# A change to a kernel

A Trainium2 kernel in raw Bass. Each change is traced through the code before it is run; then its result is given, and at the end why.

## The inputs

From the reference program:

~~~python
D_MODEL = 1024
BATCH = 1
SEQ = 512
DEPTH = 1
DEC_BATCH = 1
DEC_SEQ = 1024
PAST_LEN = 128
GRID_W = 64
HEAD_DIM = 64
N_Q_HEADS = 8
N_KV_HEADS = 2
Q_PER_KV = N_Q_HEADS // N_KV_HEADS
ATTN_WIDTH = N_Q_HEADS * HEAD_DIM
KV_WIDTH = N_KV_HEADS * HEAD_DIM
POOL_WINDOWS = (2, 4, 8, 16)
N_POOL_GROUPS = len(POOL_WINDOWS)
POOL_WIDTH = D_MODEL - ATTN_WIDTH
POOL_GROUP_DIM = POOL_WIDTH // N_POOL_GROUPS
MIX_WIDTH = ATTN_WIDTH + POOL_WIDTH
IN_WIDTH = ATTN_WIDTH + 2 * KV_WIDTH + POOL_WIDTH
D_FF = 4 * D_MODEL
Q_BLOCK = 128
ROPE_THETA = 10000.0
EPS = 1e-6
kernel_name = "hymba_attn_pool_encoder"
_drawn_inputs = setup_inputs
def setup_inputs(seed: int = 0) -> dict:
    key = jax.random.key(seed)
    ks = jax.random.split(key, 13)
    f32 = jnp.float32
    def nrm(k, shape, scale):
        return jax.random.normal(k, shape, f32) * scale
    return {
        "x_prompt": nrm(ks[0], (BATCH, SEQ, D_MODEL), 1.0),
        "x_sample": nrm(ks[1], (DEC_BATCH, DEC_SEQ, D_MODEL), 1.0),
        "norm1_g": 1.0 + nrm(ks[2], (DEPTH, D_MODEL), 0.05),
        "w_in": nrm(ks[3], (DEPTH, D_MODEL, IN_WIDTH), D_MODEL ** -0.5),
        "q_norm_g": 1.0 + nrm(ks[4], (DEPTH, HEAD_DIM), 0.05),
        "k_norm_g": 1.0 + nrm(ks[5], (DEPTH, HEAD_DIM), 0.05),
        "w_pool": nrm(ks[6], (DEPTH, N_POOL_GROUPS, POOL_GROUP_DIM, POOL_GROUP_DIM), POOL_GROUP_DIM ** -0.5),
        "pool_scale": 1.0 + nrm(ks[7], (DEPTH, POOL_WIDTH), 0.1),
        "w_out": nrm(ks[8], (DEPTH, MIX_WIDTH, D_MODEL), MIX_WIDTH ** -0.5),
        "norm2_g": 1.0 + nrm(ks[9], (DEPTH, D_MODEL), 0.05),
        "w_up": nrm(ks[10], (DEPTH, D_MODEL, D_FF), D_MODEL ** -0.5),
        "w_down": nrm(ks[11], (DEPTH, D_FF, D_MODEL), D_FF ** -0.5),
    }
def setup_inputs(seed=0):
    import zlib
    import numpy as np
    out = dict(_drawn_inputs(seed))
    spreads = {}
    factors = {'q_norm_g': 8.0, 'k_norm_g': 8.0}
    for name, (base, spread) in spreads.items():
        noise = np.random.default_rng([zlib.crc32(name.encode()), seed]).standard_normal(out[name].shape)
        drawn = base * np.exp(spread * noise) if base else spread * noise
        out[name] = __import__('jax').numpy.asarray(drawn.astype(out[name].dtype))
    for name, factor in factors.items():
        out[name] = (out[name] * factor).astype(out[name].dtype)
    return out
~~~

## The kernel

This version passes the check below. Parts that the changes do not touch are left out, as marked.

~~~python
from contextlib import ExitStack
import numpy as np
import concourse.bass as bass
from concourse import mybir
ALU = mybir.AluOpType
ACT = mybir.ActivationFunctionType
AX = mybir.AxisListType
F32 = mybir.dt.float32
F32R = mybir.dt.float32r
P = 128
D = 1024
KT = D // P
HEAD = 64
NQ, NKV = 8, 2
NQK = NQ + NKV
ATT = NQ * HEAD
QKW = NQK * HEAD
QKVW = ATT + 2 * NKV * HEAD
GROUPS = 4
WINDOWS = (2, 4, 8, 16)
INW = QKVW + GROUPS * P
SEQ_P, SEQ_S = 512, 1024
T = SEQ_P + SEQ_S
TT = T // P
NB = T // 512
FF = 4 * D
FC = 256
FT = FC // P
NCH = FF // FC
PAD = 8
WINDOW_STEPS = 2 * sum(g + 2 for g in range(GROUPS))
EPS = 1e-6
SCALE = HEAD ** -0.5
THETA = 10000.0
GRID_W = 64
SEQS = ((0, SEQ_P), (SEQ_P, SEQ_S))
UP0 = (0, SEQ_P + 2 * PAD)
UPW = T + 4 * PAD
def hybrid_layer(nc, x, g1, w_in, gqk, w_pool, pool_scale, w_out, g2, w_up, w_down,
                 ident_d, rope_d, edge_d, y):
    with ExitStack() as ctx:
        def sem(name):
            return ctx.enter_context(nc.semaphore(name))
        def at(name, off, shape, dt=F32):
            return nc.alloc_sbuf_tensor_at(name, [P] + shape, dt, offset=BASE + off)
        BASE = 640
# ... lines 47 to 61 left out
        M = 1536
        X = M
# ... lines 64 to 73 left out
        R = X + 24576 + 4 * GROUPS * UPW
        QT = at("QT", R, [5, T])
        wraw = at("wraw", R, [KT, INW])
        V = at("V", R + 30720, [TT, NKV, 2 * HEAD], F32R)
        S = R + 43008
# ... lines 79 to 82 left out
        W = S + 114688
# ... lines 84 to 87 left out
        KA = at("KA", S, [NKV, T], F32R)
        KB = at("KB", S + 12288, [NKV, T], F32R)
        prob = at("prob", S + 24576, [2, 4, 1024])
        pThi = at("pThi", S + 57344, [4, 512], F32R)
        pTlo = at("pTlo", S + 65536, [4, 512], F32R)
        Qs = at("Qs", S + 73728, [4, 512], F32R)
        Vg = at("Vg", S + 81920, [SEQ_S // P, 2 * HEAD], F32R)
        o_full = at("o_full", S + 86016, [2, 512])
# ... lines 96 to 107 left out
        C = R2 + 65536
# ... lines 109 to 124 left out
        ps = ctx.enter_context(nc.psum_tensor("ps", [P, 8, 512], F32))
# ... lines 126 to 139 left out
        rsx_done = sem("rsx_done")
        xs_done = sem("xs_done")
        xT_done = sem("xT_done")
        hT_hi = sem("hT_hi")
        hT_lo = sem("hT_lo")
        qkv_done = sem("qkv_done")
        u_done = sem("u_done")
        u_saved = sem("u_saved")
        qk_copied = sem("qk_copied")
        qk_squared = sem("qk_squared")
        v_hi = sem("v_hi")
        v_lo = sem("v_lo")
        qk_summed = sem("qk_summed")
        msqk_done = sem("msqk_done")
        rsqk_done = sem("rsqk_done")
        qn_done = sem("qn_done")
        qg_done = sem("qg_done")
        cos_done = sem("cos_done")
        sin_done = sem("sin_done")
        rope_done = sem("rope_done")
        qkT_done = sem("qkT_done")
        qkT_saved = sem("qkT_saved")
        win_step = sem("win_step")
        win_done = sem("win_done")
        win_edge = sem("win_edge")
        k_hi = sem("k_hi")
        k_lo = sem("k_lo")
        k_dup = [sem("k_dup0"), sem("k_dup1")]
        vg_done = sem("vg_done")
        q_hi = sem("q_hi")
        q_lo = sem("q_lo")
        s_done = sem("s_done")
        max_done = sem("max_done")
        exp_done = sem("exp_done")
        inv_done = sem("inv_done")
        norm_done = sem("norm_done")
        pT_done = sem("pT_done")
        pT_hi = sem("pT_hi")
        pT_lo = sem("pT_lo")
        pv_done = sem("pv_done")
        o_copied = sem("o_copied")
        o_moved = [sem("o_moved0"), sem("o_moved1")]
        o_saved = sem("o_saved")
        wp_in = sem("wp_in")
        wp_hi = sem("wp_hi")
        wp_lo = sem("wp_lo")
        d_hi = sem("d_hi")
        d_lo = sem("d_lo")
        z_done = sem("z_done")
        z_act = sem("z_act")
        z_dve = sem("z_dve")
        wo_in = sem("wo_in")
        wo_hi = sem("wo_hi")
        wo_lo = sem("wo_lo")
        g2_in = sem("g2_in")
        x2_in = [sem(f"x2_in{i}") for i in range(2)]
        c_hi = sem("c_hi")
        c_lo = sem("c_lo")
        out_done = sem("out_done")
        x2_done = sem("x2_done")
        x2_stored = [sem(f"x2_stored{i}") for i in range(2)]
# ... lines 201 to 223 left out
        STEPS, GRP = 8, 4
        class Seq:
            def __init__(self, n):
                self.n = n
                self.start, self.len = SEQS[n]
                self.per = 1 if n == 0 else 4
                self.tiles = 1024 // self.len
                self.halves = 2 if n == 0 else 1
                self.kts = self.len // P
            def job(self, pair, idx):
                return NQ // 2 * self.n + pair * self.per + idx
            def turn(self, pair, idx, k):
                return self.job(pair, idx) * STEPS + k
            def group(self, pair, idx, u):
                return self.job(pair, idx) * GRP + u
            def out(self, pair, idx, half):
                return NQ * self.n + pair * self.per * self.halves + idx + half * (self.n == 0)
            def parity(self, pair, idx):
                return (idx if self.n else pair) % 2
            def half_of(self, idx, k):
                return idx % 2 if self.n else k // self.kts
        seqs = [Seq(0), Seq(1)]
        OUTS = NQ + 2 * NQ
        GROUPS_ALL = seqs[1].group(NQ // 2, 0, 0)
        def pair_kv(pair):
            return pair // (NQ // 2 // NKV)
        def later_job(s, pair, idx, ahead):
            pair, idx = pair + (idx + ahead) // s.per, (idx + ahead) % s.per
            if isinstance(pair, int) and pair >= NQ // 2:
                if s.n == 1:
                    return None
                over = (pair - NQ // 2) * s.per + idx
                return seqs[1], over // seqs[1].per, over % seqs[1].per
            return s, pair, idx
        def scored_in(s, pair, idx, k):
            if k % 2 == 0:
                return None
            later = later_job(s, pair, idx, 1 if k == 1 else 2)
            return later and (*later, (k // 2 + 3) % GRP)
        def transposed_in(s, pair, idx, k):
            if k + 2 < STEPS:
                return s, pair, idx, k + 2
            later = later_job(s, pair, idx, 1)
            return later and (*later, k + 2 - STEPS)
        def exped_in(s, pair, idx, k):
            if k % 2 == 0:
                return None
            later = later_job(s, pair, idx, 1 if k < 4 else 2)
            return later and (*later, (k // 2 + 2) % GRP)
        def inverted_in(s, pair, idx, k):
            if k % 2:
                return None
            if k:
                return exped_in(s, pair, idx, k - 1)
            later = later_job(s, pair, idx, 1)
            return later and (*later, 1)
        def q_split_in(s, pair, idx, k):
            later = later_job(s, pair, idx, 3)
            if later and (k == 4 or (k == 6 and later[0].halves == 2)):
                return (*later, (k - 4) // 2)
            return None
        def z_saver(m):
            return (z_act, m // 3 + 1) if m % 3 == 0 else (z_dve, m - m // 3)
        def unit_columns(m):
            g, b = m // NB, m % NB
            s = min(b, 1)
            return g, b, pool_pos(s) + b * 512 - SEQS[s][0]
        def pool_pos(s):
            return UP0[s] + PAD
        @block.sync
        def _(sp):
# ... lines 295 to 305 left out
            def load_x(t, i):
                sp.wait_ge(xs_done, t - 1)
                sp.dma_start(xin[:, i], x[bass.ds(t * P, P)]).then_inc(x_in[i], 16)
            def load_rope(t, i):
                sp.wait_ge(cos_done, t - 1)
                sp.wait_ge(sin_done, t - 1)
                sp.dma_start(rope[:, i], rope_d[bass.ds(t, 1)].rearrange("a p c h -> (a p) c h")
                             ).then_inc(rope_in[i], 16)
            load_x(2, 0)
# ... lines 315 to 332 left out
            sp.dma_start(woraw[:], w_out.rearrange("(k p) n -> p k n", p=P)).then_inc(wo_in, 16)
            def move_out(s, pair, idx, half):
                n = s.out(pair, idx, half)
                a, b = half * 64, (1 - half) * 64
                sp.wait_ge(o_copied, n + 1)
                sp.dma_start(o_part[a:a + 64], o_full[b:b + 64, half]).then_inc(o_moved[half], 16)
            for pair in range(NQ // 2):
                for half in range(2):
                    move_out(seqs[0], pair, 0, half)
            with sp.Fori(0, NQ // 2 - 1) as pair:
                for idx in range(4):
                    move_out(seqs[1], pair, idx, idx % 2)
            for idx in range(4):
                if idx == 2:
                    sp.wait_ge(s_done, seqs[1].group(NQ // 2, 0, 0))
                    sp.dma_start(wp_raw[:], w_pool.rearrange("g c e -> c g e")).then_inc(wp_in, 16)
                move_out(seqs[1], NQ // 2 - 1, idx, idx % 2)
            sp.wait_ge(z_done, GROUPS * NB)
            sp.dma_start(g2b[:], g2.partition_broadcast(P)).then_inc(g2_in, 16)
# ... lines 352 to 356 left out
            with sp.Fori(0, TT // 2 - 1) as h:
                t = h * 2
                for i in range(2):
                    sp.wait_ge(x2_done, t + i + 1)
                    sp.dma_start(y[bass.ds((t + i) * P, P)], x2in[:, i]).then_inc(x2_stored[i], 16)
                for i in range(2):
                    sp.wait_ge(x2_stored[i], t * 8 + 16)
                    sp.wait_ge(xs2_done, t + i + 1)
                    sp.dma_start(x2in[:, i], x[bass.ds((t + i + 2) * P, P)]).then_inc(x2_in[i], 16)
            for i in range(2):
                sp.wait_ge(x2_done, TT - 1 + i)
# ... lines 368 to 376 left out
            with sp.Fori(1, NCH) as c:
                sp.wait_ge(wu_hi, c)
                sp.wait_ge(wu_lo, c)
                sp.dma_start(wuraw[:], w_up[bass.ds(c, 1)].rearrange("a p k f -> (a p) k f")).then_inc(wu_in, 16)
                sp.wait_ge(wd_hi, c)
                sp.wait_ge(wd_lo, c)
                sp.dma_start(wdraw[:], w_down[bass.ds(c * FC, FC)].rearrange("(f p) n -> p f n", p=P)
                             ).then_inc(wd_in, 16)
            for b in range(NB):
# ... lines 386 to 390 left out
        def _(pe):
            def three(out, w_hi, w_lo, m_hi, m_lo, start, stop):
                pe.matmul(out, w_hi, m_hi, start=start, stop=False)
                pe.matmul(out, w_hi, m_lo, start=False, stop=False)
                return pe.matmul(out, w_lo, m_hi, start=False, stop=stop)
            def transpose_x(t):
                pe.wait_ge(xs_done, t + 1)
                pe.wait_ge(hT_lo, t)
                for k in range(KT):
                    mm = pe.transpose(psw[:, k * P:(k + 1) * P], xs[:, k * P:(k + 1) * P], ident[:])
                mm.then_inc(xT_done, 1)
            def project_qkv(t, i):
                buf, tok = i // 2, (i % 2) * P
                pe.wait_ge(hT_lo, t + 1)
                pe.wait_ge(qk_copied, t)
                pe.wait_ge(v_lo, t)
                for out, c0, c1 in ((ps[:, 2, :], 0, 512), (ps[:, 3, 0:QKVW - 512], 512, QKVW)):
                    for k in range(KT):
                        if i == 0 and c0 == 0:
                            pe.wait_ge(wi_lo, k + 1)
                        mm = three(out, hThi[:, buf, k, tok:tok + P], hTlo[:, buf, k, tok:tok + P],
                                   wihi[:, k, c0:c1], wilo[:, k, c0:c1], k == 0, k == KT - 1)
                mm.then_inc(qkv_done, 1)
            def project_u(p, buf):
                pe.wait_ge(u_saved, p)
                for g in range(GROUPS):
                    c0 = QKVW + g * P
                    for k in range(KT):
                        mm = three(ps[:, 4 + g // 2, (g % 2) * 256:(g % 2) * 256 + 256],
                                   wihi[:, k, c0:c0 + P], wilo[:, k, c0:c0 + P],
                                   hThi[:, buf, k, :], hTlo[:, buf, k, :], k == 0, k == KT - 1)
                mm.then_inc(u_done, 1)
            def transpose_qk(t, i):
                pe.wait_ge(rope_done, t + 1)
                pe.wait_ge(qkT_saved, t)
                for j in range(5):
                    mm = pe.transpose(psw[:, 3072 + j * P:3072 + (j + 1) * P],
                                      roped[:, i % 2, 2 * j:2 * j + 2].rearrange("p h d -> p (h d)"), ident[:])
                mm.then_inc(qkT_done, 1)
            def project_block(n, last):
                for i in range(4):
                    t = n * 4 + i
                    project_qkv(t, i)
                    if not (last and i >= 2):
                        transpose_x(t + 2)
                    if i % 2:
                        project_u(n * 2 + i // 2, i // 2)
                        transpose_qk(t - 1, i - 1)
                        transpose_qk(t, i)
            pe.wait_ge(const_in, 5 * 16)
            transpose_x(0)
            transpose_x(1)
            with pe.Fori(0, NB - 1) as n:
                project_block(n, False)
            project_block(NB - 1, True)
            def scores(s, pair, idx, u):
                g = s.group(pair, idx, u)
                half = u // 2 if s.n == 0 else 0
                if u % (GRP // s.halves) == 0:
                    pe.wait_ge(q_lo, s.out(pair, idx, half) + 1)
                pe.wait_ge(k_dup[s.n], 64)
                if not isinstance(g, int) or g >= 2:
                    pe.wait_ge(exp_done, g - 1)
                kv = pair_kv(pair)
                for h in range(2):
                    qt = u if s.n else 2 * (u % 2) + h
                    key0 = s.start + h * 512 * s.n
                    out = ps[:, 2 * (u % 2) + h]
                    q = Qs[:, 2 * s.parity(pair, idx) + half, qt * P:(qt + 1) * P]
                    pe.matmul(out, q, KA[:, bass.ds(kv, 1), key0:key0 + 512].rearrange("p a c -> p (a c)"),
                              start=True, stop=False)
                    mm = pe.matmul(out, q, KB[:, bass.ds(kv, 1), key0:key0 + 512].rearrange("p a c -> p (a c)"),
                                   start=False, stop=True)
                mm.then_inc(s_done, 1)
            def transpose_p(s, pair, idx, k):
                half = s.half_of(idx, k) if s.n == 0 else 0
                if k % s.kts == 0:
                    pe.wait_ge(norm_done, s.group(pair, idx, (half + 1) * GRP // s.halves))
                if k < 2 and not (s.n == 0 and pair == 0):
                    pe.wait_ge(pT_lo, s.turn(pair, idx, k) - 1)
                for qt in range(4):
                    u, c0 = (qt, 0) if s.n else (2 * half + qt // 2, (qt % 2) * 512)
                    c0 += (k % s.kts) * P
                    mm = pe.transpose(ps[:, 4 + k % 3, qt * P:(qt + 1) * P],
                                      prob[:, s.parity(pair, idx), u, c0:c0 + P], ident[:])
                mm.then_inc(pT_done, 1)
            def values(s, pair, idx, k):
                kt = k % s.kts
                if kt == 0:
                    n = s.out(pair, idx, s.half_of(idx, k) if s.n == 0 else 0)
                    if not isinstance(n, int) or n > 0:
                        pe.wait_ge(o_copied, n)
                if s.n and idx == 0 and k % 4 == 0:
                    pe.wait_ge(vg_done, 2 * pair + 1 + k // 4)
                pe.wait_ge(pT_lo, s.turn(pair, idx, k) + 1)
                v = Vg[:, kt] if s.n else V[:, kt, pair_kv(pair)]
                pe.matmul(ps[:, 7], v, pThi[:, k % 4], start=(kt == 0), stop=False)
                pe.matmul(ps[:, 7], v, pTlo[:, k % 4], start=False, stop=(kt == s.kts - 1)
                          ).then_inc(pv_done, 1)
            def attend(s, pair):
                for idx in range(s.per):
                    for k in range(STEPS):
                        if transposed_in(s, pair, idx, k):
                            transpose_p(*transposed_in(s, pair, idx, k))
                        if scored_in(s, pair, idx, k):
                            scores(*scored_in(s, pair, idx, k))
                        values(s, pair, idx, k)
            for u in range(GRP):
                scores(seqs[0], 0, 0, u)
            scores(seqs[0], 1, 0, 0)
# ... lines 501 to 503 left out
            scores(seqs[0], 1, 0, 2)
            for pair in range(NQ // 2):
                attend(seqs[0], pair)
            with pe.Fori(0, NQ // 2 - 1) as pair:
                attend(seqs[1], pair)
            attend(seqs[1], NQ // 2 - 1)
            pe.wait_ge(wp_lo, 1)
            for m in range(GROUPS * NB):
# ... lines 512 to 517 left out
            def project_out(t, i):
                pe.wait_ge(c_lo, t + 1)
                if not isinstance(t, int) or t >= 2:
                    pe.wait_ge(x2_done, t - 1)
                for h in range(2):
                    for k in range(KT):
                        mm = three(ps[:, 2 * i + h], chi[:, i, k], clo[:, i, k],
                                   wohi[:, k, h * 512:(h + 1) * 512], wolo[:, k, h * 512:(h + 1) * 512],
                                   k == 0, k == KT - 1)
                mm.then_inc(out_done, 1)
            def transpose_x2(t):
                pe.wait_ge(xs2_done, t + 1)
                pe.wait_ge(h2_lo, t)
                for k in range(KT):
                    mm = pe.transpose(psw[:, 2048 + k * P:2048 + (k + 1) * P], xs2[:, k * P:(k + 1) * P], ident[:])
                mm.then_inc(xT2_done, 1)
# ... lines 534 to 572 left out
            def mlp_chunk(c):
                up_block(c, 0)
                up_block(c, 1)
                down_block(c, 0)
                up_block(c, 2)
                down_block(c, 1)
                down_block(c, 2)
# ... lines 580 to 583 left out
        def _(act):
            def copy(out, in_, **kw):
                return act.activation(out, in_, ACT.Copy, **kw)
            def square_x(t, i):
                act.wait_ge(x_in[i], 16 * (t // 2) + 16)
                act.wait_ge(msx_done, t)
                act.wait_ge(ssx_done, t)
                act.activation(junk[:], xin[:, i], ACT.Square, accum_out=ssx[:]).then_inc(ssx_done, 1)
            def split_hT(t, i):
                act.wait_ge(xT_done, t + 1)
                copy(hThi[:, i // 2, :, (i % 2) * P:(i % 2) * P + P],
                     psw[:, 0:D].rearrange("p (k c) -> p k c", k=KT)).then_inc(hT_hi, 1)
            def split_wi(k):
                act.wait_ge(w_in_in[k], 16)
                copy(wihi[:, k], wraw[:, k]).then_inc(wi_hi, 1)
# ... lines 599 to 637 left out
            def split_k(seg):
                c0, n = SEQS[seg]
                for kv in range(NKV):
                    a = kv * 64
                    ins = copy(KA[a:a + 64, kv, c0:c0 + n], QT[a:a + 64, 4, c0:c0 + n])
                ins.then_inc(k_hi, 1)
            act.wait_ge(qkT_saved, TT)
            act.wait_ge(u_done, TT // 2)
            split_k(0)
            def split_q(s, pair, idx, unit):
                j = s.job(pair, idx)
                half = s.half_of(idx, unit * s.kts)
                a, c0 = half * 64, s.start + idx // 2 * 512
                if not isinstance(j, int) or j >= 2:
                    act.wait_ge(s_done, GRP * (j - 1))
                copy(Qs[a:a + 64, 2 * s.parity(pair, idx) + unit], QT[a:a + 64, bass.ds(pair, 1), c0:c0 + 512]
                     .rearrange("p a c -> p (a c)")).then_inc(q_hi, 1)
            def exps(s, pair, idx, u):
                act.wait_ge(max_done, s.group(pair, idx, u) + 1)
                b = s.parity(pair, idx)
                for h in range(s.tiles):
                    c0, q = h * s.len, u * s.tiles + h
                    ins = act.activation(prob[:, b, u, c0:c0 + s.len],
                                         psw[:, (u % 2) * 1024 + c0:(u % 2) * 1024 + c0 + s.len],
                                         ACT.Exp, bias=nmax[:, b, q:q + 1], accum_out=rsum[:, b, q:q + 1])
                ins.then_inc(exp_done, 1)
            def split_p(s, pair, idx, k):
                act.wait_ge(pT_done, s.turn(pair, idx, k) + 1)
                copy(pThi[:, k % 4], ps[:, 4 + k % 3]).then_inc(pT_hi, 1)
            def copy_out(s, pair, idx, half):
                n = s.out(pair, idx, half * (s.n == 0))
                last = s.kts * (half + 1) if s.n == 0 else STEPS
                act.wait_ge(pv_done, s.turn(pair, idx, last))
                if not isinstance(n, int) or n >= 2:
                    act.wait_ge(o_saved, n - 1)
                copy(o_full[:, half], ps[:, 7]).then_inc(o_copied, 1)
            def attend(s, pair):
                for idx in range(s.per):
                    for k in range(STEPS):
                        if transposed_in(s, pair, idx, k):
                            split_p(*transposed_in(s, pair, idx, k))
                        if exped_in(s, pair, idx, k):
                            exps(*exped_in(s, pair, idx, k))
                        if q_split_in(s, pair, idx, k):
                            split_q(*q_split_in(s, pair, idx, k))
                        if k % s.kts == s.kts - 1:
                            copy_out(s, pair, idx, s.half_of(idx, k))
            for unit in range(2):
                split_q(seqs[0], 0, 0, unit)
            for u in range(GRP):
                exps(seqs[0], 0, 0, u)
                if u < 2:
                    split_q(seqs[0], 1, 0, u)
            split_q(seqs[0], 2, 0, 0)
            exps(seqs[0], 1, 0, 0)
            split_p(seqs[0], 0, 0, 0)
            split_q(seqs[0], 2, 0, 1)
            split_p(seqs[0], 0, 0, 1)
            exps(seqs[0], 1, 0, 1)
            split_k(1)
            for pair in range(NQ // 2):
                attend(seqs[0], pair)
            with act.Fori(0, NQ // 2 - 1) as pair:
                attend(seqs[1], pair)
            attend(seqs[1], NQ // 2 - 1)
            act.wait_ge(wp_in, 16)
            copy(wphi[:], wp_raw[:]).then_inc(wp_hi, 1)
            def split_d(m):
                g, b, c0 = unit_columns(m)
                if m >= 2:
                    act.wait_ge(z_done, m - 1)
                copy(dhi[:, m % 2], up[:, g, c0:c0 + 512]).then_inc(d_hi, 1)
            act.wait_ge(win_step, WINDOW_STEPS)
            act.wait_ge(o_saved, OUTS)
            act.wait_ge(wo_in, 16)
# ... lines 713 to 723 left out
            def split_c(t, i):
                if not isinstance(t, int) or t >= 2:
                    act.wait_ge(out_done, t - 1)
                copy(chi[:, i], concat[:, :, bass.ds(t * P, P)]).then_inc(c_hi, 1)
            def square_x2(t, i):
                act.wait_ge(x2_done, t + 1)
                act.wait_ge(ms2_done, t)
                act.wait_ge(ss2_done, t)
                act.activation(psw[:, 3072:4096], x2in[:, i], ACT.Square, accum_out=ssx[:]).then_inc(ss2_done, 1)
            def split_h2(t):
                act.wait_ge(xT2_done, t + 1)
                copy(h2hi[:, :, bass.ds(t * P, P)], psw[:, 2048:3072].rearrange("p (k c) -> p k c", k=KT)
                     ).then_inc(h2_hi, 1)
            def split_wu(c):
                act.wait_ge(wu_in, 16 * c + 16)
                act.wait_ge(up_done, FT * NB * c)
                copy(wuhi[:], wuraw[:]).then_inc(wu_hi, 1)
# ... lines 741 to 755 left out
            def hidden(c, b):
                for f in range(FT):
                    n = (c * NB + b) * FT + f
                    act.wait_ge(up_done, n + 1)
                    act.wait_ge(sq_done, n)
                    act.wait_ge(hid_hi_done, n)
                    act.activation(relu[:], ps[:, 6 + f], ACT.Relu).then_inc(relu_done, 1)
                    act.wait_ge(relu_done, n + 1)
                    act.activation(hid_hi[:, b, f], relu[:], ACT.Square).then_inc(hid_hi_done, 1)
            def mlp_chunk(c, last):
                hidden(c, 0)
                act.wait_ge(wd_in, 16 * c + 16)
                act.wait_ge(down_done, TT * c)
                copy(wdhi[:], wdraw[:]).then_inc(wd_hi, 1)
                hidden(c, 1)
                hidden(c, 2)
                if not last:
                    split_wu(c + 1)
# ... lines 774 to 777 left out
        def _(dve):
            def minus(out, a, b):
                return dve.tensor_tensor(out, a, b.bitcast(F32), ALU.subtract)
            def scale_x(t, i):
                dve.wait_ge(rsx_done, t + 1)
                dve.wait_ge(xT_done, t)
                dve.scalar_tensor_tensor(xs[:], xin[:, i], rsx[:, 0:1], g1b[:], ALU.mult, ALU.mult
                                         ).then_inc(xs_done, 1)
            def split_hT(t, i):
                dve.wait_ge(hT_hi, t + 1)
                c0 = (i % 2) * P
                minus(hTlo[:, i // 2, :, c0:c0 + P], psw[:, 0:D].rearrange("p (k c) -> p k c", k=KT),
                      hThi[:, i // 2, :, c0:c0 + P]).then_inc(hT_lo, 1)
            def split_wi(k):
                dve.wait_ge(wi_hi, k + 1)
                minus(wilo[:, k], wraw[:, k], wihi[:, k]).then_inc(wi_lo, 1)
            dve.wait_ge(g1_scaled, 1)
            scale_x(0, 0)
# ... lines 796 to 805 left out
            def project_block(n, last):
                for i in range(4):
                    t = n * 4 + i
                    dve.wait_ge(v_hi, t + 1)
                    minus(V[:, bass.ds(t, 1), :, HEAD:].rearrange("p a v d -> p (a v) d"),
                          ps[:, 3, P:2 * P].rearrange("p (v d) -> p v d", v=NKV),
                          V[:, bass.ds(t, 1), :, 0:HEAD].rearrange("p a v d -> p (a v) d")).then_inc(v_lo, 1)
                    dve.wait_ge(qk_squared, t + 1)
                    dve.wait_ge(msqk_done, t)
                    dve.tensor_reduce(ssqk[:], qksq[:], AX.X, ALU.add).then_inc(qk_summed, 1)
                    if not (last and i >= 2):
                        split_hT(t + 2, (i + 2) % 4)
                    if not (last and i >= 1):
                        scale_x(t + 3, (i + 3) % 2)
                    dve.wait_ge(rsqk_done, t + 1)
                    dve.wait_ge(sin_done, t)
                    dve.tensor_tensor(qn[:], qk[:], rsqk[:].unsqueeze(2).to_broadcast([P, NQK, HEAD]), ALU.mult
                                      ).then_inc(qn_done, 1)
                    dve.wait_ge(qn_done, t + 1)
                    dve.tensor_tensor(qn[:], qn[:], gqkb[:], ALU.mult).then_inc(qg_done, 1)
                    dve.wait_ge(qg_done, t + 1)
                    dve.wait_ge(rope_in[i % 2], 16 * (t // 2) + 16)
                    dve.wait_ge(qkT_done, t - i % 2)
                    r = roped[:, i % 2]
                    dve.tensor_tensor(r, qn[:], rope[:, i % 2, 0].unsqueeze(1).to_broadcast([P, NQK, HEAD]),
                                      ALU.mult).then_inc(cos_done, 1)
                    dve.wait_ge(cos_done, t + 1)
                    dve.wait_ge(sin_done, t + 1)
                    dve.tensor_tensor(r, r, qsin[:], ALU.add).then_inc(rope_done, 1)
            with dve.Fori(0, NB - 1) as n:
                project_block(n, False)
            project_block(NB - 1, True)
            def split_k(seg):
                c0, n = SEQS[seg]
                dve.wait_ge(k_hi, seg + 1)
                for kv in range(NKV):
                    a = kv * 64
                    ins = minus(KB[a:a + 64, kv, c0:c0 + n], QT[a:a + 64, 4, c0:c0 + n], KA[a:a + 64, kv, c0:c0 + n])
                ins.then_inc(k_lo, 1)
            split_k(0)
            def split_q(s, pair, idx, unit):
                half = s.half_of(idx, unit * s.kts)
                a, b, c0 = half * 64, (1 - half) * 64, s.start + idx // 2 * 512
                slot = 2 * s.parity(pair, idx) + unit
                dve.wait_ge(q_hi, s.out(pair, idx, unit) + 1)
                minus(Qs[b:b + 64, slot], QT[a:a + 64, bass.ds(pair, 1), c0:c0 + 512]
                      .rearrange("p a c -> p (a c)"), Qs[a:a + 64, slot]).then_inc(q_lo, 1)
            def maxes(s, pair, idx, u):
                dve.wait_ge(s_done, s.group(pair, idx, u) + 1)
                dve.tensor_reduce(nmax[:, s.parity(pair, idx), u * s.tiles:(u + 1) * s.tiles],
                                  psw[:, (u % 2) * 1024:(u % 2) * 1024 + 1024].rearrange("p (q c) -> p q c", c=s.len),
                                  AX.X, ALU.max, negate=True).then_inc(max_done, 1)
            def inverses(s, pair, idx, u):
                b, q0, q1 = s.parity(pair, idx), u * s.tiles, (u + 1) * s.tiles
                dve.wait_ge(exp_done, s.group(pair, idx, u) + 1)
                dve.reciprocal(rinv[:, b, q0:q1], rsum[:, b, q0:q1]).then_inc(inv_done, 1)
            def group_values(pair, part):
                k0, k1 = part * 4, part * 4 + 4
                t0 = SEQS[1][0] // P
                dve.tensor_copy(Vg[:, k0:k1], V[:, t0 + k0:t0 + k1, bass.ds(pair_kv(pair), 1), :]
                                .rearrange("p t a d -> p t (a d)").bitcast(F32)).then_inc(vg_done, 1)
            def split_p(s, pair, idx, k):
                dve.wait_ge(pT_hi, s.turn(pair, idx, k) + 1)
                minus(pTlo[:, k % 4], ps[:, 4 + k % 3], pThi[:, k % 4]).then_inc(pT_lo, 1)
            def attend(s, pair, last=False):
                for idx in range(s.per):
                    for k in range(STEPS):
                        if inverted_in(s, pair, idx, k):
                            inverses(*inverted_in(s, pair, idx, k))
                        if s.n and idx == 0 and k == 1:
                            dve.wait_ge(pv_done, s.turn(pair, 0, 0))
                            group_values(pair, 1)
                        if s.n and idx == 3 and k == 6 and not last:
                            dve.wait_ge(pv_done, s.turn(pair, 3, 4))
                            group_values(pair + 1, 0)
                        if transposed_in(s, pair, idx, k):
                            split_p(*transposed_in(s, pair, idx, k))
                        if scored_in(s, pair, idx, k):
                            maxes(*scored_in(s, pair, idx, k))
                        if k == 6:
                            for kq in (4, 6):
                                if q_split_in(s, pair, idx, kq):
                                    split_q(*q_split_in(s, pair, idx, kq))
            for unit in range(2):
                split_q(seqs[0], 0, 0, unit)
            maxes(seqs[0], 0, 0, 0)
            for u in range(1, GRP):
                maxes(seqs[0], 0, 0, u)
                split_q(*((seqs[0], 1, 0, u - 1) if u < 3 else (seqs[0], 2, 0, 0)))
                inverses(seqs[0], 0, 0, u - 1)
            inverses(seqs[0], 0, 0, GRP - 1)
            maxes(seqs[0], 1, 0, 0)
            split_p(seqs[0], 0, 0, 0)
            inverses(seqs[0], 1, 0, 0)
            split_q(seqs[0], 2, 0, 1)
            maxes(seqs[0], 1, 0, 1)
            split_p(seqs[0], 0, 0, 1)
            maxes(seqs[0], 1, 0, 2)
            split_k(1)
            group_values(0, 0)
            for pair in range(NQ // 2):
                attend(seqs[0], pair)
            with dve.Fori(0, NQ // 2 - 1) as pair:
                attend(seqs[1], pair)
            attend(seqs[1], NQ // 2 - 1, True)
            dve.wait_ge(wp_hi, 1)
            minus(wplo[:], wp_raw[:], wphi[:]).then_inc(wp_lo, 1)
            for m in range(GROUPS * NB):
                if m < KT:
                    dve.wait_ge(wo_hi, m + 1)
                    minus(wolo[:, m], woraw[:, m], wohi[:, m]).then_inc(wo_lo, 1)
                if m % 3:
                    g, b, _ = unit_columns(m)
                    dve.wait_ge(z_done, m + 1)
                    dve.tensor_scalar(concat[:, 4 + g, b * 512:(b + 1) * 512], ps[:, m % 4],
                                      pscale[:, g:g + 1], None, ALU.mult).then_inc(z_dve, 1)
            def split_c(t, i):
                dve.wait_ge(c_hi, t + 1)
                minus(clo[:, i], concat[:, :, bass.ds(t * P, P)], chi[:, i]).then_inc(c_lo, 1)
            def residual(t, i):
                dve.wait_ge(out_done, t + 1)
                dve.wait_ge(x2_in[i], 16 * (t // 2) + 16)
                dve.tensor_tensor(x2in[:, i], x2in[:, i], psw[:, i * 1024:(i + 1) * 1024], ALU.add
                                  ).then_inc(x2_done, 1)
            def scale_x2(t, i):
                dve.wait_ge(rs2_done, t + 1)
                dve.wait_ge(xT2_done, t)
                dve.scalar_tensor_tensor(xs2[:], x2in[:, i], rsx[:, 0:1], g2b[:], ALU.mult, ALU.mult
                                         ).then_inc(xs2_done, 1)
            def split_h2(t):
                dve.wait_ge(h2_hi, t + 1)
                minus(h2lo[:, :, bass.ds(t * P, P)], psw[:, 2048:3072].rearrange("p (k c) -> p k c", k=KT),
                      h2hi[:, :, bass.ds(t * P, P)]).then_inc(h2_lo, 1)
            def split_wu(c):
                dve.wait_ge(wu_hi, c + 1)
                minus(wulo[:], wuraw[:], wuhi[:]).then_inc(wu_lo, 1)
            split_c(0, 0)
            split_c(1, 1)
# ... lines 944 to 958 left out
            def hidden(c, b):
                for f in range(FT):
                    n = (c * NB + b) * FT + f
                    dve.wait_ge(relu_done, n + 1)
                    dve.wait_ge(hid_lo_done, n)
                    dve.tensor_tensor(hsq[:], relu[:], relu[:], ALU.mult).then_inc(sq_done, 1)
                    dve.wait_ge(sq_done, n + 1)
                    dve.wait_ge(hid_hi_done, n + 1)
                    minus(hid_lo[:, b, f], hsq[:], hid_hi[:, b, f]).then_inc(hid_lo_done, 1)
            def accumulate(c, b):
                dve.wait_ge(y_in[b], 16)
                for t in range(4 * b, 4 * b + 4):
                    dve.wait_ge(down_done, c * TT + t + 1)
                    r = (t % 3) * 1024
                    dve.tensor_tensor(yacc[:, t], yacc[:, t], psw[:, r:r + 1024], ALU.add).then_inc(acc_done, 1)
            def mlp_chunk(c, last):
                hidden(c, 0)
                dve.wait_ge(wd_hi, c + 1)
                minus(wdlo[:], wdraw[:], wdhi[:]).then_inc(wd_lo, 1)
                hidden(c, 1)
                accumulate(c, 0)
                hidden(c, 2)
                accumulate(c, 1)
                if not last:
                    split_wu(c + 1)
                accumulate(c, 2)
# ... lines 985 to 988 left out
        def _(pool):
# ... lines 990 to 993 left out
            pool.wait_ge(mexp_set, 1)
            def rsqrt_mean(out, tmp, total, eps, started, done, n):
                pool.tensor_tensor(tmp, total, eps, ALU.add).then_inc(started, 1)
                pool.wait_ge(started, n + 1)
                pool.tensor_tensor(out, tmp, mexp[:, 0:tmp.shape[1]], ALU.pow).then_inc(done, 1)
            def norm_x(t):
                pool.wait_ge(ssx_done, t + 1)
                pool.wait_ge(xs_done, t)
                rsqrt_mean(rsx[:], msx[:], ssx[:], epsx[:], msx_done, rsx_done, t)
# ... lines 1003 to 1005 left out
            norm_x(1)
            pool.tensor_scalar(gqkb[:, 0:NQ], gqkb[:, 0:NQ], SCALE * HEAD ** 0.5, 1.0, ALU.mult, ALU.mult)
            pool.tensor_scalar(gqkb[:, NQ:], gqkb[:, NQ:], HEAD ** 0.5, 1.0, ALU.mult, ALU.mult
                               ).then_inc(gq_scaled, 1)
            norm_x(2)
            def project_block(n, last):
                for i in range(4):
                    t = n * 4 + i
                    if not (last and i >= 1):
                        norm_x(t + 3)
                    pool.wait_ge(qk_summed, t + 1)
# ... lines 1017 to 1031 left out
            project_block(NB - 1, True)
            steps = [(s, g, m) for s in range(2) for g in range(GROUPS) for m in range(g + 2)]
            def window_step(k):
                s, g, m = steps[k]
                n, w = SEQS[s][1], WINDOWS[g]
                if k:
                    pool.wait_ge(win_step, k)
                if m <= g:
                    size = n + 2 * PAD - (2 << m) + 1
                    src = up[:, g, UP0[s]:UP0[s] + n + 2 * PAD] if m == 0 else sw[:, (m + 1) % 2]
                    pool.tensor_tensor(sw[:, m % 2, 0:size], src[:, 0:size], src[:, 1 << m:(1 << m) + size],
                                       ALU.add).then_inc(win_step, 1)
                    return
                first = PAD - w // 2
                sums = sw[:, g % 2, first:first + n]
                for e, part in enumerate((sums[:, 0:PAD], sums[:, n - PAD:n])):
                    ins = pool.tensor_tensor(part, part, edge[:, g, e * PAD:(e + 1) * PAD], ALU.mult)
                ins.then_inc(win_edge, 1)
                pool.wait_ge(win_edge, s * GROUPS + g + 1)
                pool.tensor_scalar(sums, sums, 1.0 / w, 1.0, ALU.mult, ALU.mult).then_inc(win_done, 1)
                pool.wait_ge(win_done, s * GROUPS + g + 1)
                c0 = pool_pos(s)
                pool.tensor_tensor(up[:, g, c0:c0 + n], sums, up[:, g, c0:c0 + n], ALU.subtract
                                   ).then_inc(win_step, 1)
            assert len(steps) == WINDOW_STEPS
            pool.wait_ge(u_saved, TT // 2)
            pool.wait_ge(u_done, TT // 2)
            done = 0
            def normalize(s, pair, idx, u):
                b = s.parity(pair, idx)
                pool.wait_ge(inv_done, s.group(pair, idx, u) + 1)
                for h in range(s.tiles):
                    p = prob[:, b, u, h * s.len:(h + 1) * s.len]
                    q = u * s.tiles + h
                    ins = pool.tensor_scalar(p, p, rinv[:, b, q:q + 1], 1.0, ALU.mult, ALU.mult)
                ins.then_inc(norm_done, 1)
            def add_out(n, normalized):
                half = n % 2
                pair, c0 = (n // 2, 0) if n < NQ else ((n - NQ) // 4, SEQS[1][0] + (n - NQ) % 4 // 2 * 512)
                a = half * 64
                pool.wait_ge(norm_done, normalized)
                if done:
                    pool.wait_ge(win_step, done)
                pool.wait_ge(o_copied, n + 1)
                pool.wait_ge(o_moved[half], 16 * (n // 2 + 1))
                pool.tensor_tensor(concat[a:a + 64, pair, c0:c0 + 512], o_full[a:a + 64, half],
                                   o_part[a:a + 64], ALU.add).then_inc(o_saved, 1)
                pool.wait_ge(o_saved, n + 1)
            for u in range(GRP):
                normalize(seqs[0], 0, 0, u)
            normalize(seqs[0], 1, 0, 0)
            for s in seqs:
                for pair in range(NQ // 2):
                    for idx in range(s.per):
                        nxt, nxt2 = later_job(s, pair, idx, 1), later_job(s, pair, idx, 2)
                        n = s.out(pair, idx, 0)
                        if nxt:
                            normalize(*nxt, 1)
                            normalize(*nxt, 2)
                        if n:
                            add_out(n - 1, min(s.group(pair, idx, 0) + GRP + 3, GROUPS_ALL))
                        if nxt:
                            normalize(*nxt, 3)
                        for _ in range(1 if s.n == 0 else 2):
                            if done < len(steps):
                                window_step(done)
                                done += 1
                        if nxt2:
                            normalize(*nxt2, 0)
                        if s.n == 0:
                            add_out(n, s.group(pair, idx, 0) + 2 * GRP + 1)
            add_out(OUTS - 1, GROUPS_ALL)
            for m in range(GROUPS * NB):
                g, b, c0 = unit_columns(m)
                pool.wait_ge(d_hi, m + 1)
                pool.tensor_tensor(dlo[:, m % 2], up[:, g, c0:c0 + 512], dhi[:, m % 2].bitcast(F32),
                                   ALU.subtract).then_inc(d_lo, 1)
            def norm_x2(t):
                pool.wait_ge(ss2_done, t + 1)
                pool.wait_ge(xs2_done, t)
                rsqrt_mean(rsx[:], msx[:], ssx[:], epsx[:], ms2_done, rs2_done, t)
            pool.wait_ge(g2_in, 16)
            pool.tensor_scalar(g2b[:], g2b[:], D ** 0.5, 1.0, ALU.mult, ALU.mult).then_inc(g2_scaled, 1)
            with pool.Fori(0, TT) as t:
                norm_x2(t)
def rope_tables():
    f32 = np.float32
    n_freq = HEAD // 4
    inv = (f32(THETA) ** (-np.arange(n_freq, dtype=f32) / f32(n_freq))).astype(f32)
    out = []
    for _, n in SEQS:
        pos = np.arange(n)
        ids = np.stack([pos // GRID_W, pos % GRID_W], 1).astype(f32)
        ang = (ids[:, :, None] * inv).astype(f32)
        c, s = np.cos(ang), np.sin(ang)
        out.append(np.stack([np.stack([c, c], 2).reshape(n, HEAD), np.stack([-s, s], 2).reshape(n, HEAD)], 1))
    return np.ascontiguousarray(np.concatenate(out).reshape(TT, P, 2, HEAD).astype(f32))
def edge_table():
    n = 4 * PAD
    out = np.zeros((GROUPS, 2 * PAD), np.float32)
    for g, w in enumerate(WINDOWS):
        t = np.arange(n)
        lo, hi = np.clip(t - w // 2, 0, n), np.clip(t - w // 2 + w, 0, n)
        fix = np.float32(w) / (hi - lo).astype(np.float32)
        out[g] = np.concatenate([fix[:PAD], fix[-PAD:]])
    return np.ascontiguousarray(np.broadcast_to(out, (P, GROUPS, 2 * PAD)))
def kernel(x_prompt, x_sample, norm1_g, w_in, q_norm_g, k_norm_g, w_pool, pool_scale, w_out,
# ... lines 1139 to 1143 left out
    arrays = {
        "in_x": np.concatenate([a(x_prompt)[0], a(x_sample)[0]]),
        "in_g1": a(norm1_g)[0],
        "in_w_in": a(w_in)[0],
        "in_gqk": np.stack([gq] * NQ + [gk] * NKV),
        "in_w_pool": a(w_pool)[0],
        "in_pool_scale": a(pool_scale)[0].reshape(GROUPS, P).T,
# ... lines 1151 to 1160 left out
    args = [nc.dram_tensor(k, v.shape, mybir.dt.from_np(v.dtype), kind="ExternalInput").ap()
            for k, v in arrays.items()]
    y = nc.dram_tensor("out_y", (T, D), F32, kind="ExternalOutput").ap()
    hybrid_layer(nc, *args, y)
    r = run_bass_kernel_spmd(nc, [arrays], core_ids=[0])
    out = r.results[0]["out_y"]
    return out[None, :SEQ_P], out[None, SEQ_P:]
~~~

## The check

Each version is built for the chip and then run in the instruction-level simulator with its race detector on. The run must end, and the outputs must be finite and agree with the reference within bounds. A version can fail by a data race, a semaphore race, a deadlock, NaN or inf, wrong values, a read of memory that it has not written, or a refusal by the build. The simulator fills memory that was never written with NaN and refuses most reads of bytes that still belong to an earlier tile.

## Change 1, to the kernel above

~~~diff
--- before.py
+++ after.py
@@ -167,7 +167,7 @@
         k_dup = [sem("k_dup0"), sem("k_dup1")]
         vg_done = sem("vg_done")
         q_hi = sem("q_hi")
-        q_lo = sem("q_lo")
+        q_lo = [sem("q_lo_prompt"), sem("q_lo_sample")]
         s_done = sem("s_done")
         max_done = sem("max_done")
         exp_done = sem("exp_done")
@@ -447,7 +447,7 @@
                 g = s.group(pair, idx, u)
                 half = u // 2 if s.n == 0 else 0
                 if u % (GRP // s.halves) == 0:
-                    pe.wait_ge(q_lo, s.out(pair, idx, half) + 1)
+                    pe.wait_ge(q_lo[s.n], s.out(pair, idx, half) - NQ * s.n + 1)
                 pe.wait_ge(k_dup[s.n], 64)
                 if not isinstance(g, int) or g >= 2:
                     pe.wait_ge(exp_done, g - 1)
@@ -843,13 +843,11 @@
                     ins = minus(KB[a:a + 64, kv, c0:c0 + n], QT[a:a + 64, 4, c0:c0 + n], KA[a:a + 64, kv, c0:c0 + n])
                 ins.then_inc(k_lo, 1)
             split_k(0)
-            def split_q(s, pair, idx, unit):
-                half = s.half_of(idx, unit * s.kts)
-                a, b, c0 = half * 64, (1 - half) * 64, s.start + idx // 2 * 512
-                slot = 2 * s.parity(pair, idx) + unit
-                dve.wait_ge(q_hi, s.out(pair, idx, unit) + 1)
-                minus(Qs[b:b + 64, slot], QT[a:a + 64, bass.ds(pair, 1), c0:c0 + 512]
-                      .rearrange("p a c -> p (a c)"), Qs[a:a + 64, slot]).then_inc(q_lo, 1)
+            def split_q(pair, unit):
+                a, b = unit * 64, (1 - unit) * 64
+                slot = 2 * (pair % 2) + unit
+                dve.wait_ge(q_hi, 2 * pair + unit + 1)
+                minus(Qs[b:b + 64, slot], QT[a:a + 64, pair, 0:SEQ_P], Qs[a:a + 64, slot]).then_inc(q_lo[0], 1)
             def maxes(s, pair, idx, u):
                 dve.wait_ge(s_done, s.group(pair, idx, u) + 1)
                 dve.tensor_reduce(nmax[:, s.parity(pair, idx), u * s.tiles:(u + 1) * s.tiles],
@@ -884,20 +882,21 @@
                             maxes(*scored_in(s, pair, idx, k))
                         if k == 6:
                             for kq in (4, 6):
-                                if q_split_in(s, pair, idx, kq):
-                                    split_q(*q_split_in(s, pair, idx, kq))
+                                q_split = q_split_in(s, pair, idx, kq)
+                                if q_split and q_split[0].n == 0:
+                                    split_q(q_split[1], q_split[3])
             for unit in range(2):
-                split_q(seqs[0], 0, 0, unit)
+                split_q(0, unit)
             maxes(seqs[0], 0, 0, 0)
             for u in range(1, GRP):
                 maxes(seqs[0], 0, 0, u)
-                split_q(*((seqs[0], 1, 0, u - 1) if u < 3 else (seqs[0], 2, 0, 0)))
+                split_q(*((1, u - 1) if u < 3 else (2, 0)))
                 inverses(seqs[0], 0, 0, u - 1)
             inverses(seqs[0], 0, 0, GRP - 1)
             maxes(seqs[0], 1, 0, 0)
             split_p(seqs[0], 0, 0, 0)
             inverses(seqs[0], 1, 0, 0)
-            split_q(seqs[0], 2, 0, 1)
+            split_q(2, 1)
             maxes(seqs[0], 1, 0, 1)
             split_p(seqs[0], 0, 0, 1)
             maxes(seqs[0], 1, 0, 2)
@@ -1065,6 +1064,16 @@
                     q = u * s.tiles + h
                     ins = pool.tensor_scalar(p, p, rinv[:, b, q:q + 1], 1.0, ALU.mult, ALU.mult)
                 ins.then_inc(norm_done, 1)
+            def split_q(s, pair, idx, normalized):
+                a, b = idx % 2 * 64, (1 - idx % 2) * 64
+                c0, m = s.start + idx // 2 * 512, s.out(pair, idx, 0) - NQ + 1
+                pool.wait_ge(norm_done, normalized)
+                if done:
+                    pool.wait_ge(win_step, done)
+                pool.wait_ge(q_hi, NQ + m)
+                pool.tensor_tensor(Qs[b:b + 64, 2 * (idx % 2)], QT[a:a + 64, pair, c0:c0 + 512],
+                                   Qs[a:a + 64, 2 * (idx % 2)].bitcast(F32), ALU.subtract).then_inc(q_lo[1], 1)
+                pool.wait_ge(q_lo[1], m)
             def add_out(n, normalized):
                 half = n % 2
                 pair, c0 = (n // 2, 0) if n < NQ else ((n - NQ) // 4, SEQS[1][0] + (n - NQ) % 4 // 2 * 512)
@@ -1092,7 +1101,7 @@
                             add_out(n - 1, min(s.group(pair, idx, 0) + GRP + 3, GROUPS_ALL))
                         if nxt:
                             normalize(*nxt, 3)
-                        for _ in range(1 if s.n == 0 else 2):
+                        for _ in range(2 if done < len(steps) // 2 else 1):
                             if done < len(steps):
                                 window_step(done)
                                 done += 1
@@ -1100,6 +1109,9 @@
                             normalize(*nxt2, 0)
                         if s.n == 0:
                             add_out(n, s.group(pair, idx, 0) + 2 * GRP + 1)
+                        nxt3 = later_job(s, pair, idx, 3)
+                        if nxt3 and nxt3[0].n:
+                            split_q(*nxt3, s.group(pair, idx, 0) + 2 * GRP + 1)
             add_out(OUTS - 1, GROUPS_ALL)
             for m in range(GROUPS * NB):
                 g, b, c0 = unit_columns(m)
~~~

### Trace

**Step 1, the hunks.**
- `q_lo` becomes a list of two semaphores, `q_lo_prompt` and `q_lo_sample`.
- PE `scores` waits `q_lo[s.n]` at `s.out(pair, idx, half) - NQ * s.n + 1`.
- DVE `split_q(pair, unit)` now covers only the prompt: `Qs` slots 0 to 3, increments on `q_lo[0]`.
- DVE `attend` skips the sample splits, and the opening calls are renamed to the new arguments.
- Pool gains `split_q`, which writes `Qs` slots 0 and 2 and increments `q_lo[1]`.
- The number of window steps per Pool job changes from `1 if s.n == 0 else 2` to `2 if done < len(steps) // 2 else 1`.
- Pool calls `split_q` at the end of a job when the job three ahead is a sample job.

**Step 2, prompt counts on `q_lo[0]`.** Is every prompt wait met? DVE opens with (0,0), (0,1), (1,0), (1,1), (2,0), (2,1). In `attend(seqs[0], 0)` at k = 6, kq = 4 and kq = 6 give pair 3, units 0 and 1. That makes 8 increments. PE waits at 2·pair + half + 1, at most 8. For pair 1, `later_job` returns `(seqs[1], 0, 0)`, and the test `q_split[0].n == 0` drops it. `slot = 2 * (pair % 2) + unit` and columns 0 to 512 match the old prompt values. This count holds.

**Step 3, sample counts on `q_lo[1]`.** Sample jobs are 4 to 19. Pool calls cover jobs three ahead of jobs 1 to 16, so 16 splits in order. For sample (0,0), m = 8 − 8 + 1 = 1. For (1,2), m = 14 − 8 + 1 = 7. For (3,3), m = 23 − 8 + 1 = 16. PE waits 4·pair + idx + 1, the same numbers, and one engine increments in order because each split waits for its own `q_lo[1]`. `pool.wait_ge(q_hi, NQ + m)` ranges from 9 to 24, and ACT makes 8 prompt and 16 sample increments. Closed.

**Step 4, buffers of the new Pool split.** Could Pool overwrite `Qs` while PE still reads it? ACT for job j waits `s_done >= GRP * (j - 1)`: 12 for job 4 (slot 0, last used by job 2), 16 for job 5 (slot 2, last used by job 3). Pool then waits ACT's `q_hi`, so PE's earlier reads are ordered before the Pool write. ACT's next copy over the half that Pool read also waits those scores, which waited `q_lo[1]`. `QT` was complete before ACT's splits by `act.wait_ge(qkT_saved, TT)`, and Pool inherits that through `q_hi`.

The operands are SBUF only. Both inputs start at partition a and the output at b, 0 or 64. The Trainium skill's GPSIMD page warns that consecutive Pool instructions are not a barrier between its cores; the split waits earlier Pool work through `norm_done` and `win_step`, and waits itself through `q_lo[1]`. The skill states no rule against the shifted output. No race is found here.

**Step 5, waits before the Pool split.** Could the split wait on something that PE does later than the score needing it? For current job c the argument is 4c + 9. `norm_done` at that point counts all groups up to job c+1 plus group 0 of job c+2, which is 4(c+2) + 1, the same number. The inverse of (c+2, 0) comes in DVE job c at k = 6, and ACT's `q_hi` for c+3 in job c at k = 4. PE scores (c+3, 0) in job c+1 at k = 3. Each provider precedes the user, so the split closes no cycle.

**Step 6, DVE after the removal.** The removed waits on `q_hi` for the sample guarded only the removed `minus`. The other DVE reads in `attend` keep their waits on `exp_done`, `s_done`, `pv_done` and `pT_hi`. Nothing is lost.

**Step 7, the window steps.** Does the new rate still issue them all? `steps` has, per sequence, g + 2 entries for g = 0 to 3: 2 + 3 + 4 + 5 = 14, so 28 in all. `assert len(steps) == WINDOW_STEPS` checks the length of the list, not how many were issued.

The Pool loop runs 4 prompt jobs (`per` = 1) and 16 sample jobs (`per` = 4), 20 trips. The old rate offered 4 + 32 = 36, cut at 28 by `if done < len(steps)`.

The new rate tests `done < 14`. Trips 1 to 7 start with done = 0, 2, 4, 6, 8, 10, 12 and issue two each, reaching 14. Trip 8 starts with 14, so it issues one and reaches 15. Trips 8 to 20 are 13 trips of one each: 14 + 13 = 27.

The final trip therefore leaves `done` = 27. Step index 27, `(1, 3, 4)`, is never issued; it is the correction, scaling and subtraction for the sample's fourth pool group. After the loop come `add_out(OUTS - 1, GROUPS_ALL)` and the `dlo` loop, both printed in full, with no `window_step` call.

**Step 8, who waits for the missing step.** Each `window_step` increments `win_step` exactly once, on either branch, so its final value is 27. ACT runs `act.wait_ge(win_step, WINDOW_STEPS)`, where `WINDOW_STEPS` = 2·14 = 28. That wait cannot be met. `split_d` is defined before it and its calls follow in the omitted ACT lines, so `d_hi` stays at 0 and Pool stops at `pool.wait_ge(d_hi, 1)`. PE cannot finish the pool units, sync stops at `z_done >= 24`, and the output stage is never reached. Pool's own waits on `win_step` use `done`, at most 27, and do not stall.

**Step 9, forecast.** The moved split has matching counts and ordered buffers. The shortage of one window step is fixed by Python loop counts and occurs on every schedule: 27 increments against a wait for 28. Attention should proceed to its end, after which ACT waits for ever and the other engines wait on it. The expected first failure is a deadlock; omitted lines on other engines do not change Pool's printed loop.

Verdict before the run: it deadlocks (chance of passing: 2 in 100).

### Result

The version deadlocked.

~~~text
DeadlockException: Deadlock detected!
simulate(): machine quiescent with 53 timeline(s) still parked — deadlock:
  core 0 I-2584: parked on SemWait { wait: SyncWait { sync_type: semaphore, id: 172, ant_name: Some("d_lo"), wait_mode: sem_ge_imm, wait_value: Some(1), wait_reg: None }, receive_overhead_ns: 29 }
  core 0 I-265: parked on SemWait { wait: SyncWait { sync_type: semaphore, id: 173, ant_name: Some("z_done"), wait_mode: sem_ge_imm, wait_value: Some(12), wait_reg: None }, receive_overhead_ns: 0 }
  core 0 I-4416: parked on SemWait { wait: SyncWait { sync_type: semaphore, id: 144, ant_name: Some("win_step"), wait_mode: sem_ge_imm, wait_value: Some(28), wait_reg: None }, receive_overhead_ns: 4 }
  core 0 I-5527: parked on SemWait { wait: SyncWait { sync_type: semaphore, id: 177, ant_name: Some("wo_hi"), wait_mode: sem_ge_imm, wait_value: Some(1), wait_reg: None }, receive_overhead_ns: 7 }
~~~

## Trying a fix

Steps 7 and 8 found it: ACT's `win_step` wait for 28 meets 27 increments. The `z_done` wait is 12 (`GROUPS * NB`), not step 8's 24. A repair needs one more issued step; letting `done == 14` still take two keeps the new spread.

~~~diff
--- before.py
+++ after.py
@@ -1102,5 +1102,5 @@
                         if nxt:
                             normalize(*nxt, 3)
-                        for _ in range(2 if done < len(steps) // 2 else 1):
+                        for _ in range(2 if done <= len(steps) // 2 else 1):
                             if done < len(steps):
                                 window_step(done)
~~~

Trips 1 to 8 now start with `done` from 0 to 14 and issue two steps each, making 16; trips 9 to 20 issue twelve, making exactly 28. The last step comes in the final trip, before `add_out(OUTS - 1, GROUPS_ALL)`, which waits for it. Window steps wait only on Pool's own semaphores, so no new cycle is expected. The remaining risk is a fault in the output stage, which the deadlock hid. Chance of passing: 92 in 100.

The patched version passed the check.

The patched version passed, so the run confirms the forecast: with 28 steps issued, the output stage that the deadlock hid ends with right values. It was not run on a chip. The patch cures the fault and gives up no part of the change. The total is now exact, with no spare step, so an assertion on `done` after the 20-trip loop would guard the next change of rate. The moved split was not tested alone.

## Why change 1 failed

A semaphore wait for at least a count needs increments from its producers that add up to that count, and in the printed code `window_step` alone raises `win_step`, by 1 a call. Before the change, the rate offered 4 + 32 = 36 issues, and `if done < len(steps)` cut them at 28, so eight spare issues protected the wait. The code's arithmetic settles that a chip would hang too; the Trainium skill's "Debugging Trainium Hangs" page lists unsatisfiable semaphore waits as a cause of hangs.

The trace in hindsight. The verdict before the run was right. Step 7 decided it, and its count holds. Step 8 is false in "`z_done >= 24`": `GROUPS * NB` is 4 · 3 = 12. Step 8 also places the `split_d` calls in "the omitted ACT lines", which rests on left-out code; the parked `d_lo` wait agrees with it. The pass of the patched version, which keeps the moved split, agrees with steps 2 to 6 in the simulator.

To carry over. When a change alters how many steps each trip of a build-time loop issues, add up the issued steps over all trips and compare the total with the constant that a consumer waits for. An assertion on the list's length does not count the issues.
